# A change to a kernel

A Trainium2 kernel in Tile for eight cores. Each change is traced through the code before it is run; then its result is given, and at the end why.

## The inputs

From the reference program:

~~~python
D_MODEL = 1024
BATCH = 1
SEQ = 1024
DEPTH = 1
N_META = 16
GRID_W = 64
EXPAND = 2
D_MIX = EXPAND * D_MODEL
GLA_WIDTH = D_MIX // 2
GLA_HEADS = 4
GLA_DV = GLA_WIDTH // GLA_HEADS
GLA_DK = GLA_DV // 2
GLA_KEY_WIDTH = GLA_HEADS * GLA_DK
GLA_GATE_RANK = 16
GLA_TAU = 16.0
GLA_CHUNK = 64
NA_WIDTH = D_MIX - GLA_WIDTH
NA_HEAD_DIM = 64
NA_HEADS = NA_WIDTH // NA_HEAD_DIM
NA_WIN_H_MAX = 8
NA_WIN_W = 16
RMS_EPS = 1e-6
IN_SPLIT_WIDTHS = (GLA_KEY_WIDTH, GLA_KEY_WIDTH, GLA_WIDTH, GLA_GATE_RANK, GLA_GATE_RANK, GLA_WIDTH,
                   NA_WIDTH, NA_WIDTH, NA_WIDTH, NA_WIDTH)
D_IN_PROJ = sum(IN_SPLIT_WIDTHS)
kernel_name = "hybrid_gla_natten_meta_encoder"
_drawn_inputs = setup_float32
def setup_float32(seed: int = 0) -> dict:
    key = jax.random.key(0)
    ks = jax.random.split(key, 16)
    f32 = jnp.float32
    nrm = lambda k, s, sc: jax.random.normal(k, s, f32) * sc
    return {
        "x": nrm(ks[0], (BATCH, SEQ, D_MODEL), 1.0),
        "meta_tokens": nrm(ks[1], (N_META, D_MODEL), 1.0),
        "norm_g": 1.0 + nrm(ks[2], (DEPTH, D_MODEL), 0.02),
        "w_in": nrm(ks[3], (DEPTH, D_MODEL, D_IN_PROJ), D_MODEL ** -0.5),
        "w_decay_fwd": nrm(ks[4], (DEPTH, GLA_GATE_RANK, GLA_KEY_WIDTH), GLA_GATE_RANK ** -0.5),
        "b_decay_fwd": nrm(ks[5], (DEPTH, GLA_KEY_WIDTH), 0.1),
        "w_decay_bwd": nrm(ks[6], (DEPTH, GLA_GATE_RANK, GLA_KEY_WIDTH), GLA_GATE_RANK ** -0.5),
        "b_decay_bwd": nrm(ks[7], (DEPTH, GLA_KEY_WIDTH), 0.1),
        "gla_out_norm_g": 1.0 + nrm(ks[8], (DEPTH, GLA_DV), 0.02),
        "q_norm_g": 1.0 + nrm(ks[9], (DEPTH, NA_HEAD_DIM), 0.02),
        "k_norm_g": 1.0 + nrm(ks[10], (DEPTH, NA_HEAD_DIM), 0.02),
        "rpb": nrm(ks[11], (DEPTH, NA_HEADS, 2 * NA_WIN_H_MAX - 1, 2 * NA_WIN_W - 1), 0.02),
        "meta_bias": nrm(ks[12], (DEPTH, NA_HEADS, N_META), 0.02),
        "w_out": nrm(ks[13], (DEPTH, D_MIX, D_MODEL), D_MIX ** -0.5),
    }
def setup_float32(seed=0):
    import zlib
    import numpy as np
    out = dict(_drawn_inputs(seed))
    spreads = {}
    factors = {'norm_g': 3.417,
     'b_decay_fwd': 4.758,
     'b_decay_bwd': 4.898,
     'gla_out_norm_g': 7.612,
     'q_norm_g': 8.0,
     'k_norm_g': 8.0,
     'rpb': 8.0,
     'meta_bias': 8.0}
    for name, (base, spread) in spreads.items():
        noise = np.random.default_rng([zlib.crc32(name.encode()), seed]).standard_normal(out[name].shape)
        drawn = base * np.exp(spread * noise) if base else spread * noise
        out[name] = __import__('jax').numpy.asarray(drawn.astype(out[name].dtype))
    for name, factor in factors.items():
        out[name] = (out[name] * factor).astype(out[name].dtype)
    return out
def setup_inputs():
    return {k: jnp.asarray(v).astype(jnp.bfloat16) for k, v in setup_float32(0).items()}
~~~

## The kernel

This version passes the check below.

~~~python
from contextlib import ExitStack
import ml_dtypes
import numpy as np
import concourse.bass as bass
import concourse.tile as tile
from concourse import mybir
from concourse.libnrt import PhysicalAddress, get_dma_mask_from_physical, logical_to_physical_core_id
from concourse.masks import make_identity
BF = mybir.dt.bfloat16
F32 = mybir.dt.float32
U16 = mybir.dt.uint16
ACT = mybir.ActivationFunctionType
OP = mybir.AluOpType
AX = mybir.AxisListType
NEG = -1.0e30
GROUP = [list(range(8))]
C8 = ("core_a", "core_b", "hbm")
C4 = ("core_a", "core_b")
def input_shard_spec():
    return {
        "w_decay_fwd": (None, None, C4),
        "b_decay_fwd": (None, C4),
        "w_decay_bwd": (None, None, C4),
        "b_decay_bwd": (None, C4),
        "gla_out_norm_g": (None, "hbm"),
        "rpb": (None, C8, None, None),
        "meta_bias": (None, C8, None),
    }
def _na_masks():
    out = np.zeros((2, 3, 128, 440), np.float32)
    for cb in range(2):
        for v, (q0, k0, nr) in enumerate(((0, 0, 8), (4, 0, 11), (12, 8, 8))):
            for qr in range(4):
                r = q0 + qr
                rs = min(max(r - 4, 0), 8)
                for qc in range(32):
                    c = cb * 32 + qc
                    cs = min(max(c - 8, 0), 48)
                    m = np.full((nr, 40), NEG, np.float32)
                    for i in range(nr):
                        if rs <= k0 + i < rs + 8:
                            lo = cs - cb * 24
                            m[i, lo:lo + 16] = 0.0
                    out[cb, v, qr * 32 + 31 - qc, :nr * 40] = m.reshape(-1)
    return out
def _consts():
    blk = np.zeros((128, 128), np.float32)
    blk[:64, :64] = 1.0 / 64
    blk[64:, 64:] = 1.0 / 64
    mf = np.zeros((128, 128), np.float32)
    mb = np.zeros((128, 128), np.float32)
    for j in range(128):
        for i in range(128):
            if i // 64 == j // 64:
                mf[j, i] = float(i >= j)
                mb[j, i] = float(i <= j)
    flip = np.zeros((128, 128), np.float32)
    for q in range(128):
        flip[q // 32 * 32 + 31 - q % 32, q] = 1.0
    rep = np.zeros((128, 128), np.float32)
    for p in range(128):
        rep[p % 32, p] = 1.0
    early = np.concatenate([blk, mf, mb, mf, mb, flip, rep], axis=1)
    return early, _na_masks().transpose(2, 0, 1, 3).reshape(128, -1)
def _rev(ap):
    (p, (st, n)) = ap.ap
    return bass.AP(ap.tensor, ap.offset + (n - 1) * st, [list(p), [-st, n]])
def kernel(tc, ins, outs):
    nc = tc.nc
    V, S, G, T = nc.vector, nc.scalar, nc.gpsimd, nc.tensor
    pid = nc.sync.partition_id()
    x, win, wout = ins["x"][0], ins["w_in"][0], ins["w_out"][0]
    c_early, c_masks = _consts()
    d_early = nc.inline_tensor(c_early.astype(ml_dtypes.bfloat16), name="cearly")
    d_masks = nc.inline_tensor(c_masks.astype(ml_dtypes.bfloat16), name="cmasks")
    d_pad = nc.dram_tensor("rpbpad", [30, 96], BF)
    d_v3 = nc.dram_tensor("v3", [2, 16, 40, 128], BF)
    with tc.sbuf_pool(name="c", bufs=1) as cp, tc.sbuf_pool(name="x", bufs=1) as xp, tc.sbuf_pool(name="r", bufs=2) as rp, ExitStack() as banks:
        S.preload_act_table_set("natural_log_exp_and_others")
        pp = banks.enter_context(tc.psum_pool(name="ps1", bufs=2, reuse_waits="tile"))
        def bank(tag, bufs):
            return lambda: pp.tile([128, 512], F32, name=tag, tag=tag, bufs=bufs)
        mm, yt, acct, tpb = bank("mm", 2), bank("y", 2), bank("u", 2), bank("tp", 2)
        def tpt():
            return tpb()[:].bitcast(BF)
        warm = cp.tile([128, 128], BF, name="warm")
        V.memset(warm[:], 0.0)
        wps = yt()
        for i in range(36):
            T.matmul(wps[:, 0:128], warm[:], warm[:], start=True, stop=True)
        ident = cp.tile([128, 128], BF, name="ident")
        make_identity(nc, ident[:])
        ones = cp.tile([128, 128], BF, name="ones")
        G.memset(ones[:], 1.0)
        mhalf = cp.tile([128, 4], F32, name="mhalf")
        G.memset(mhalf[:], -0.5)
        eps = cp.tile([128, 1], F32, name="eps")
        G.memset(eps[:], 1e-6)
        one = cp.tile([128, 1], F32, name="one")
        G.memset(one[:], 1.0)
        xm = cp.tile([16, 1024], BF, name="xm")
        xt = [xp.tile([128, 1024], BF, name=f"x{t}", offset=2048 * t) for t in range(8)]
        ngB = cp.tile([128, 1024], BF, name="ngB")
        uT = [cp.tile([128, 8, 512], BF, name=f"uT{c}") for c in range(2)]
        uTm = cp.tile([128, 8, 16], BF, name="uTm")
        cearly = cp.tile([128, 7 * 128], BF, name="cearly_s")
        def load_x(t):
            nc.sync.dma_start(out=xt[t][:], in_=x[t * 128:(t + 1) * 128, :])
        W = {}
        def load_w(name, off, n):
            w = cp.tile([128, 8, n], BF, name="w_" + name)
            nc.sync.dma_start(out=w[:], in_=win[:, bass.ds(off, n) if not isinstance(off, int) else slice(off, off + n)].rearrange("(k p) n -> p k n", p=128))
            W[name] = w
        hd = (pid // 2) * 128
        wv = cp.tile([128, 8, 256], BF, name="w_v")
        W["v"] = wv
        def load_v(i, off):
            nc.sync.dma_start(out=wv[:, :, i * 128:(i + 1) * 128], in_=win[:, bass.ds(pid * 128 + off, 128)].rearrange("(k p) n -> p k n", p=128))
        load_x(0)
        nc.sync.dma_start(out=ngB[:], in_=ins["norm_g"][0].unsqueeze(0).to_broadcast([128, 1024]))
        load_x(1)
        load_v(0, 1024)
        load_x(2)
        nc.sync.dma_start(out=xm[:], in_=ins["meta_tokens"][:, :])
        load_v(1, 5152)
        load_x(3)
        load_w("r", 2048, 32)
        load_x(4)
        wd2 = cp.tile([32, 256], BF, name="wd2")
        G.memset(wd2[:], 0.0)
        nc.sync.dma_start(out=wd2[0:16, 0:128], in_=ins["w_decay_fwd"][0])
        nc.sync.dma_start(out=wd2[16:32, 128:256], in_=ins["w_decay_bwd"][0])
        col = cp.tile([128, 6], BF, name="col")
        nc.sync.dma_start(out=col[:, 2:3], in_=ins["b_decay_fwd"][0].unsqueeze(1))
        nc.sync.dma_start(out=col[:, 3:4], in_=ins["b_decay_bwd"][0].unsqueeze(1))
        load_x(5)
        nc.sync.dma_start(out=cearly[:], in_=d_early[:, :])
        load_x(6)
        load_x(7)
        load_w("gk", hd + 512, 128)
        load_w("gq", hd + 0, 128)
        load_w("nk", pid * 128 + 4128, 128)
        load_w("nq", pid * 128 + 3104, 128)
        for i, (nm) in enumerate(("q_norm_g", "k_norm_g")):
            for hh in range(2):
                nc.sync.dma_start(out=col[64 * hh:64 * hh + 64, i:i + 1], in_=ins[nm][0].unsqueeze(1))
        nc.sync.dma_start(out=col[:, 4:5], in_=ins["gla_out_norm_g"][0].unsqueeze(1))
        colf = cp.tile([128, 8], F32, name="colf")
        V.tensor_scalar(colf[:, 2:4], col[:, 2:4], -1.0, None, OP.mult)
        V.tensor_copy(colf[:, 4:5], col[:, 4:5])
        V.tensor_copy(colf[:, 1:2], col[:, 1:2])
        V.tensor_scalar(colf[:, 0:1], col[:, 0:1], 0.125, None, OP.mult)
        wd = cp.tile([128, 2, 128], BF, name="wd")
        rpb_s = cp.tile([30, 96], BF, name="rpb_s")
        G.memset(rpb_s[:], 0.0)
        nc.sync.dma_start(out=rpb_s[:, 32:63], in_=ins["rpb"][0].rearrange("h d j -> (h d) j"))
        nc.sync.dma_start(out=d_pad[:, :], in_=rpb_s[:])
        masks = xp.tile([128, 2, 3, 440], BF, name="masks", offset=0)
        nc.sync.dma_start(out=masks[:].rearrange("p a b c -> p (a b c)"), in_=d_masks[:, :])
        Ub = [[cp.tile([128, 12, 40], BF, name=f"U{h}{cb}") for cb in range(2)] for h in range(2)]
        for h in range(2):
            for cb in range(2):
                for qr in range(4):
                    src = bass.AP(d_pad[:, :].tensor, h * 1440 + (3 - qr) * 96 + 16 - 8 * cb, [[1, 32], [96, 12], [1, 40]])
                    nc.sync.dma_start(out=Ub[h][cb][32 * qr:32 * qr + 32, :, :], in_=src)
        mbt = cp.tile([128, 2, 16], BF, name="mbt")
        nc.sync.dma_start(out=mbt[:].rearrange("p h m -> p (h m)"), in_=ins["meta_bias"][0].rearrange("h m -> (h m)").unsqueeze(0).to_broadcast([128, 32]))
        load_w("ng", pid * 128 + 6176, 128)
        load_w("gg", pid * 128 + 2080, 128)
        wo = cp.tile([128, 16, 1024], BF, name="wo")
        xres = cp.tile([128, 1024], BF, name="xres")
        m01 = cp.tile([128, 512], BF, name="m01")
        G.memset(m01[:], 1.0)
        G.memset(m01[:].rearrange("p (c i) -> p c i", i=64)[:, :, 0:1], 0.0)
        blk = cearly[:, 0:128]
        gmask = cearly[:, 128:640]
        def norm_x(xin, P, alt):
            ss = rp.tile([128, 1], F32, name="ss", bufs=4)
            junk = rp.tile([128, 1024], BF, name="junk", bufs=1)
            S.activation(junk[:P], xin[:], ACT.Square, scale=1.0 / 32, accum_out=ss[:P])
            rs = rp.tile([128, 1], F32, name="rs", bufs=4)
            S.activation(ss[:P], ss[:P], ACT.Ln, bias=eps[:P])
            S.activation(rs[:P], ss[:P], ACT.Exp, scale=-0.5)
            xs = rp.tile([128, 1024], BF, name="xs", bufs=3)
            if alt:
                xg = rp.tile([128, 1024], BF, name="xg", bufs=2)
                G.tensor_tensor(xg[:P], xin[:], ngB[:P], OP.mult)
                V.tensor_scalar(xs[:P], xg[:P], rs[:P], None, OP.mult)
            else:
                V.scalar_tensor_tensor(xs[:P], xin[:], rs[:P], ngB[:P], OP.mult, OP.mult)
            return xs
        def transpose_x(xs, P, outT):
            tp = tpt()
            for k in range(8):
                T.transpose(tp[:, k * 128:k * 128 + P], xs[:P, k * 128:(k + 1) * 128], ident[:P, :P])
            V.tensor_copy(outT, tp[:].rearrange("p (k n) -> p k n", k=8)[:, :, 0:P])
        def fm(name, c):
            ps = mm()
            n = 16 if c == 2 else 512
            u = uTm if c == 2 else uT[c]
            for k in range(8):
                T.matmul(ps[:, :n], W[name][:, k, :], u[:, k, :], start=k == 0, stop=k == 7)
            return ps, n
        knT = [cp.tile([128, n], BF, name=f"kn{i}") for i, n in enumerate((512, 512, 16))]
        qnT = [cp.tile([128, 512], BF, name=f"qn{i}") for i in range(2)]
        def qk_norm(pre, name, c, gcol, out):
            ps, n = pre
            sq = rp.tile([128, 512], BF, name="sq")
            S.activation(sq[:, :n], ps[:, :n], ACT.Square)
            ss = yt()
            T.matmul(ss[:, :n], blk, sq[:, :n], start=True, stop=True)
            l = rp.tile([128, 512], F32, name="gs")
            S.activation(l[:, :n], ss[:, :n], ACT.Ln, bias=eps[:])
            rr = rp.tile([128, 512], F32, name="rr")
            S.activation(rr[:, :n], l[:, :n], ACT.Exp, scale=-0.5)
            if name == "nq":
                for b in range(2):
                    pv = lambda a: a[:, 256 * b:256 * (b + 1)].rearrange("p (r cb c) -> p r cb c", r=4, cb=2)
                    for cb in range(2):
                        V.scalar_tensor_tensor(out[:, 256 * b + 128 * cb:256 * b + 128 * (cb + 1)].rearrange("p (r c) -> p r c", r=4), pv(ps)[:, :, cb, :], gcol, pv(rr)[:, :, cb, :], OP.mult, OP.mult)
            else:
                V.scalar_tensor_tensor(out[:], ps[:, :n], gcol, rr[:, :n], OP.mult, OP.mult)
        gqT = [cp.tile([128, 512], BF, name=f"gq{i}") for i in range(2)]
        gkT = [cp.tile([128, n], BF, name=f"gk{i}") for i, n in enumerate((512, 512, 16))]
        qin = [[cp.tile([128, 512], BF, name=f"qin{d}{i}") for i in range(2)] for d in range(2)]
        kin = [[cp.tile([128, n], BF, name=f"kin{d}{i}") for i, n in enumerate((512, 512, 16))] for d in range(2)]
        kst = [[cp.tile([128, n], BF, name=f"kst{d}{i}") for i, n in enumerate((512, 512, 16))] for d in range(2)]
        adec = [[cp.tile([128, n], F32, name=f"a{d}{i}") for i, n in enumerate((8, 8, 1))] for d in range(2)]
        decays = {}
        def decay_gates(c):
            n = 16 if c == 2 else 512
            u = uTm if c == 2 else uT[c]
            ps = mm()
            for k in range(8):
                j = k % 4
                T.matmul(ps[32 * j:32 * j + 32, :n], W["r"][:, k, :], u[:, k, :], start=k < 4, stop=k >= 4, tile_position=(0, 32 * j))
            rT = rp.tile([128, 512], BF, name="rT")
            S.activation(rT[:, :n], ps[:, :n], ACT.Copy)
            dirs = range(1 if c == 2 else 2)
            y, yc = {}, {}
            decays[c] = y, yc
            for d in dirs:
                y[d] = yt()
                T.matmul(y[d][:, :n], wd[:, d, :], rT[:, :n], start=True, stop=True)
                yc[d] = rp.tile([128, 512], F32, name="yc")
                V.tensor_scalar(yc[d][:, :n], y[d][:, :n], colf[:, 2 + d:3 + d], 40.0, OP.add, OP.min)
                S.activation(yc[d][:, :n], yc[d][:, :n], ACT.Exp)
                S.activation(yc[d][:, :n], yc[d][:, :n], ACT.Ln, bias=one[:])
        def decay_sums(c):
            n = 16 if c == 2 else 512
            y, yc = decays[c]
            for d in range(1 if c == 2 else 2):
                V.scalar_tensor_tensor(yc[d][:, :n], y[d][:, :n], colf[:, 2 + d:3 + d], yc[d][:, :n], OP.add, OP.max)
                gs = rp.tile([128, 512], F32, name="gs")
                if d == 0:
                    V.tensor_tensor_scan(gs[:, :n], m01[:, :n], yc[d][:, :n], 0.0, OP.mult, OP.add)
                else:
                    V.tensor_tensor_scan(_rev(gs[:, :n]), m01[:, :n], _rev(yc[d][:, :n]), 0.0, OP.mult, OP.add)
                decays[d, c] = gs
        def decay_apply(c):
            n = 16 if c == 2 else 512
            for d in range(1 if c == 2 else 2):
                gs = decays[d, c]
                if c == 2:
                    last = gs[:, 15:16]
                else:
                    last = gs[:].rearrange("p (c i) -> p c i", i=64)[:, :, 0 if d else 63]
                S.activation(adec[d][c][:], last, ACT.Exp, scale=-1.0 / 16)
                ei = rp.tile([128, 512], BF, name="ei")
                S.activation(ei[:, :n], gs[:, :n], ACT.Exp, scale=1.0 / 16)
                V.tensor_tensor(kin[d][c][:], gkT[c][:], ei[:, :n], OP.mult)
                if c == 2:
                    V.tensor_scalar(kst[d][c][:], kin[d][c][:], adec[d][c][:], None, OP.mult)
                else:
                    G.tensor_tensor(kst[d][c][:].rearrange("p (c i) -> p c i", i=64), kin[d][c][:].rearrange("p (c i) -> p c i", i=64), adec[d][c][:].unsqueeze(2).to_broadcast([128, 8, 64]), OP.mult)
                if c < 2:
                    e = rp.tile([128, 512], BF, name="e")
                    S.activation(e[:], gs[:], ACT.Exp, scale=-1.0 / 16)
                    V.tensor_tensor(qin[d][c][:], gqT[c][:], e[:], OP.mult)
        def gproj(c):
            ps, n = fm("gk", c)
            S.activation(gkT[c][:], ps[:, :n], ACT.Copy)
            if c < 2:
                ps, n = fm("gq", c)
                S.activation(gqT[c][:], ps[:, :n], ACT.Copy, scale=128 ** -0.5)
        vall = cp.tile([128, 8, 256], BF, name="vall")
        vm = cp.tile([16, 256], BF, name="vm")
        def vproj(t2):
            ps = mm()
            for i in range(2):
                t = 2 * t2 + i
                for k in range(8):
                    T.matmul(ps[:, i * 256:(i + 1) * 256], uT[t // 4][:, k, (t % 4) * 128:(t % 4 + 1) * 128], wv[:, k, :], start=k == 0, stop=k == 7)
            S.activation(vall[:, 2 * t2:2 * t2 + 2, :].rearrange("p a n -> p (a n)"), ps[:], ACT.Copy, scale=0.5)
        E = mybir.EngineType
        with tc.manual_schedule(engines={E.Activation, E.DVE}):
            xs = {0: norm_x(xt[0], 128, 0)}
            for t in range(9):
                if t < 4:
                    for i in range(8):
                        T.matmul(wps[:, 0:128], xt[t][:, 0:128], xt[t][:, 128:256], start=True, stop=True)
                if t < 7:
                    xs[t + 1] = norm_x(xt[t + 1], 128, (t + 1) % 2)
                elif t == 7:
                    xs[8] = norm_x(xm, 16, 0)
                if t < 8:
                    transpose_x(xs[t], 128, uT[t // 4][:, :, (t % 4) * 128:(t % 4 + 1) * 128])
                else:
                    transpose_x(xs[8], 16, uTm[:, :, :])
                if t in (3, 5):
                    vproj((t - 3) // 2)
                if t == 7:
                    decay_gates(0)
                if t == 5:
                    wdp = mm()
                    T.matmul(wdp[:, 0:256], cearly[0:32, 768:896], wd2[:], start=True, stop=True)
                    V.tensor_scalar(wd[:].rearrange("p d n -> p (d n)"), wdp[:, 0:256], -1.0, None, OP.mult)
        AT = [cp.tile([128, 2, 2, 128], BF, name=f"AT{i}") for i in range(4)]
        for a in AT:
            G.memset(a[:], 0.0)
        kTok = [cp.tile([128, 4, 2, 128], BF, name=f"kTok{c}") for c in range(2)]
        kTm = cp.tile([16, 128], BF, name="kTm")
        St = [[cp.tile([128, 128], BF, name=f"S{d}_{c}") for c in range(16)] for d in range(2)]
        def meta_values():
            ps = mm()
            for i in range(2):
                for k in range(8):
                    T.matmul(ps[:, i * 16:(i + 1) * 16], wv[:, k, i * 128:(i + 1) * 128], uTm[:, k, :], start=k == 0, stop=k == 7)
            vmT = rp.tile([128, 32], BF, name="vmT", bufs=1)
            S.copy(vmT[:], ps[:, 0:32])
            tp = tpt()
            for i in range(2):
                T.transpose(tp[:16, i * 128:(i + 1) * 128], vmT[:, i * 16:(i + 1) * 16], ident[:])
            S.activation(vm[:], tp[:16, 0:256], ACT.Copy, scale=0.5)
        def meta_state():
            tp = tpt()
            T.transpose(tp[:16, 0:128], kst[0][2][:], ident[:])
            V.tensor_copy(kTm[:], tp[:16, 0:128])
            um = acct()
            T.matmul(um[:, 0:128], kTm[:], vm[:, 0:128], start=True, stop=True)
            V.tensor_copy(St[0][0][:], um[:, 0:128])
        def token_major_keys(c):
            tp = tpt()
            for t in range(4):
                for d in range(2):
                    T.transpose(tp[:, (t * 2 + d) * 128:(t * 2 + d + 1) * 128], kst[d][c][:, t * 128:(t + 1) * 128], ident[:])
            S.copy(kTok[c][:].rearrange("p t d n -> p (t d n)"), tp[:])
        def intra(t2):
            ps = acct()
            for i in range(2):
                t = t2 * 2 + i
                sl = slice((t % 4) * 128, (t % 4 + 1) * 128)
                for d in range(2):
                    T.matmul(ps[:, (i * 2 + d) * 128:(i * 2 + d + 1) * 128], kin[d][t // 4][:, sl], qin[d][t // 4][:, sl], start=True, stop=True)
            V.copy_predicated(AT[t2][:].rearrange("p t d n -> p (t d n)"), gmask.bitcast(U16), ps[:])
        def updates(d, c):
            us = [acct(), acct()]
            for i in range(4):
                for p in range(2):
                    T.matmul(us[p][:, i * 128:(i + 1) * 128], kTok[c][64 * p:64 * p + 64, i, d, :], vall[64 * p:64 * p + 64, 4 * c + i, 0:128], start=True, stop=True)
            return us
        def state(d, c, us):
            if c == (0 if d else 15):
                return
            uu = us[c % 2][:, (c % 8 // 2) * 128:(c % 8 // 2 + 1) * 128]
            if d and c == 15:
                V.tensor_copy(St[1][14][:], uu)
            else:
                V.scalar_tensor_tensor(St[d][c - 1 if d else c + 1][:], St[d][c][:], adec[d][c // 8][:, c % 8:c % 8 + 1], uu, OP.mult, OP.add)
        def states(d, c):
            us = updates(d, c)
            for j in range(8):
                state(d, 8 * c + (7 - j if d else j), us)
        decay_sums(0)
        gproj(0)
        decay_apply(0)
        decay_gates(1)
        decay_sums(1)
        gproj(1)
        decay_apply(1)
        meta_values()
        gproj(2)
        decay_gates(2)
        decay_sums(2)
        decay_apply(2)
        token_major_keys(0)
        vproj(2)
        vproj(3)
        meta_state()
        states(0, 0)
        intra(0)
        intra(1)
        token_major_keys(1)
        states(1, 1)
        intra(2)
        intra(3)
        states(0, 1)
        V2 = cp.tile([128, 2, 12, 128], BF, name="V2")
        G.memset(V2[0:32, :, 8:12, :], 0.0)
        for cb in range(2):
            for par in range(2):
                nc.sync.dma_start(
                    out=d_v3[cb].rearrange("(t q) c f -> q c t f", q=2)[par],
                    in_=vall[64 * par + 24 * cb:64 * par + 24 * cb + 40, :, 128:256])
        v3f = [d_v3[cb].rearrange("r c f -> (r c) f") for cb in range(2)]
        for cb in range(2):
            for s0, r0, cnt in ((0, 0, 3), (3, 4, 3), (6, 8, 2)):
                nc.sync.dma_start(out=V2[0:120, cb, s0:s0 + cnt, :], in_=v3f[cb][r0 * 40:(r0 + 3 * cnt) * 40, :].rearrange("(g p) f -> p g f", p=120))
            for s0, r0 in ((8, 6), (9, 9), (10, 13), (11, 14)):
                nc.sync.dma_start(out=V2[24:104, cb, s0, :], in_=v3f[cb][r0 * 40:(r0 + 2) * 40, :])
            for s0 in range(8, 12):
                nc.sync.dma_start(out=V2[104:120, cb, s0, :], in_=vm[:, 128:256])
        SLOTS = ((0, 1, 8), (0, 1, 2, 9), (3, 4, 5, 10), (6, 7, 11))
        for i in range(4):
            nc.sync.dma_start(out=wo[:, 4 * i:4 * i + 4, :], in_=wout[512 * i:512 * (i + 1), :].rearrange("(k p) n -> p k n", p=128))
        nc.sync.dma_start(out=xres[:], in_=x[bass.ds(pid * 128, 128), :])
        qk = [("nk", 0), ("nq", 0), ("nk", 1), ("nq", 1), ("nk", 2)]
        pre = fm(*qk[0])
        for i, (nm, c) in enumerate(qk):
            cur = pre
            pre = fm(*qk[i + 1]) if i < 4 else None
            qk_norm(cur, nm, c, colf[:, 1:2] if nm == "nk" else colf[:, 0:1], knT[c] if nm == "nk" else qnT[c])
        def silu(ps, out):
            th = rp.tile([128, 512], BF, name="ei")
            S.activation(th[:], ps, ACT.Tanh, scale=0.5)
            V.scalar_tensor_tensor(out, th[:], 1.0, ps, OP.add, OP.mult)
        gates = {(nm, c): cp.tile([128, 512], BF, name=f"s{nm}{c}") for nm in ("gg", "ng") for c in range(2)}
        for nm in ("gg", "ng"):
            for c in range(2):
                ps, _ = fm(nm, c)
                S.copy(gates[nm, c][:], ps[:])
        states(1, 0)
        for nm in ("gg", "ng"):
            for c in range(2):
                silu(gates[nm, c][:], gates[nm, c][:])
        B = {}
        for v, (nr, k0) in enumerate(((8, 4), (11, 0), (8, 0))):
            for cb in range(2):
                for h in range(2):
                    b = cp.tile([128, nr * 40 + 16], BF, name=f"B{v}{cb}{h}")
                    G.tensor_tensor(b[:, :nr * 40], Ub[h][cb][:, k0:k0 + nr, :].rearrange("p r c -> p (r c)"), masks[:, cb, v, :nr * 40], OP.add)
                    G.tensor_copy(b[:, nr * 40:], mbt[:, h, :])
                    B[v, cb, h] = b
        banks.close()
        pp = banks.enter_context(tc.psum_pool(name="ps3", bufs=2, reuse_waits="tile"))
        spt, mm, acct, tpb = bank("sp", 3), bank("g", 2), bank("ob", 1), bank("tp", 2)
        sendg = cp.tile([128, 8, 130], BF, name="sendg")
        gotg = cp.tile([128, 8, 130], BF, name="gotg")
        sendn = cp.tile([128, 8, 128], BF, name="sendn")
        gotn = cp.tile([128, 8, 128], BF, name="gotn")
        def gla_out(c):
            gs = gates["gg", c]
            o = mm()
            for i in range(4):
                t = c * 4 + i
                for d in range(2):
                    T.matmul(o[:, i * 128:(i + 1) * 128], vall[:, t, 0:128], AT[t // 2][:, t % 2, d, :], start=d == 0, stop=False, skip_group_check=True)
                for p in range(2):
                    ch = 2 * t + p
                    sl = slice((i * 2 + p) * 64, (i * 2 + p + 1) * 64)
                    T.matmul(o[:, sl], St[0][ch][:], qin[0][c][:, sl], start=False, stop=ch == 15, skip_group_check=True)
                    if ch < 15:
                        T.matmul(o[:, sl], St[1][ch][:], qin[1][c][:, sl], start=False, stop=True, skip_group_check=True)
            sq = rp.tile([128, 512], BF, name="sq")
            S.activation(sq[:], o[:], ACT.Square)
            V.scalar_tensor_tensor(sendg[:, 4 * c:4 * c + 4, 0:128], o[:].rearrange("p (t n) -> p t n", t=4), colf[:, 4:5], gs[:].rearrange("p (t n) -> p t n", t=4), OP.mult, OP.mult)
            ssp = mm()
            for i in range(4):
                T.matmul(ssp[:, i:i + 1], sq[:, i * 128:(i + 1) * 128], ones[:, 0:1], start=True, stop=True)
            V.tensor_copy(sendg[:, 4 * c:4 * c + 4, 128], ssp[:, 0:4])
            V.tensor_tensor(sendg[:, 4 * c:4 * c + 4, 129], ssp[:, 0:4], sendg[:, 4 * c:4 * c + 4, 128], OP.subtract)
        def kap(h, r0, nr, cb):
            out = []
            r = r0
            while r < r0 + nr:
                c = r // 8
                n = min(r0 + nr, 8 * c + 8) - r
                out.append((r - r0, n, knT[c][64 * h:64 * h + 64, :].rearrange("p (r w) -> p r w", w=64)[:, r - 8 * c:r - 8 * c + n, 24 * cb:24 * cb + 40]))
                r += n
            return out
        BLK = ((0, 8, 0), (0, 11, 1), (4, 11, 1), (8, 8, 2))
        blk_state = {}
        item_P = {}
        def na_scores(b, x4):
            cb, h = x4 // 2, x4 % 2
            k0, nr, v = BLK[b]
            n = nr * 40
            if x4 == 0:
                blk_state[b] = (rp.tile([128, 4], F32, name="sm", bufs=2), acct())
            q = qnT[b // 2][64 * h:64 * h + 64, (b % 2 * 2 + cb) * 128:(b % 2 * 2 + cb + 1) * 128]
            sp = spt()
            T.matmul(sp[:, :n + 16], cearly[:, 640:768], B[v, cb, h][:], start=True, stop=False, skip_group_check=True)
            for off, cnt, ka in kap(h, k0, nr, cb):
                T.matmul(sp[:, off * 40:(off + cnt) * 40], q, ka, start=False, stop=False, skip_group_check=True)
            T.matmul(sp[:, n:n + 16], q, knT[2][64 * h:64 * h + 64, :], start=False, stop=True, skip_group_check=True)
            nm = rp.tile([128, 1], F32, name="nm", bufs=4)
            V.tensor_reduce(nm[:], sp[:, :n + 16], AX.X, OP.max, negate=True)
            P = rp.tile([128, 456], BF, name="P", bufs=4)
            S.activation(P[:, :n + 16], sp[:, :n + 16], ACT.Exp, bias=nm[:], accum_out=blk_state[b][0][:, x4:x4 + 1])
            item_P[b, x4] = P
        def na_values(b, x4):
            cb, h = x4 // 2, x4 % 2
            n = BLK[b][1] * 40
            slots = SLOTS[b]
            g = len(slots)
            P = item_P[b, x4]
            sm, ob = blk_state[b]
            tp = tpt()
            for i in range(g):
                c0 = 120 * i if i < g - 1 else n + 16 - 120
                T.transpose(tp[:120, i * 128:(i + 1) * 128], P[:, c0:c0 + 120], ident[:])
            PT = rp.tile([128, 4, 128], BF, name="PT", bufs=4)
            (S.copy if x4 % 2 else V.tensor_copy)(PT[:120, :g, :].rearrange("p g n -> p (g n)"), tp[:120, :g * 128])
            for i, sl in enumerate(slots):
                T.matmul(ob[:, x4 * 64:(x4 + 1) * 64], PT[:120, i, :], V2[:120, cb, sl, h * 64:(h + 1) * 64], start=i == 0, stop=i == g - 1)
            if x4 < 3:
                return
            tpo = ob[:, 256:384].bitcast(BF)
            rc = rp.tile([128, 4], F32, name="rc", bufs=2)
            V.reciprocal(rc[:], sm[:])
            og = rp.tile([128, 256], BF, name="og")
            V.tensor_tensor(og[:].rearrange("p (h n) -> p h n", h=4), ob[:, 0:256].rearrange("p (h n) -> p h n", h=4), rc[:].unsqueeze(2).to_broadcast([128, 4, 64]), OP.mult)
            for cb in range(2):
                T.transpose(tpo[:, cb * 128:(cb + 1) * 128], og[:, cb * 128:(cb + 1) * 128], ident[:])
            dst = sendn[:, 2 * b:2 * b + 2, :].rearrange("p a n -> p (a n)").rearrange("p (r cb c) -> p cb r c", r=4, cb=2)
            gv = gates["ng", b // 2][:, (b % 2) * 256:(b % 2) * 256 + 256].rearrange("p (r cb c) -> p cb r c", r=4, cb=2)
            V.tensor_tensor(dst, tpo[:, 0:256].rearrange("p (cb r c) -> p cb r c", cb=2, r=4), gv, OP.mult)
        gla_out(0)
        gla_out(1)
        with tc.collective(replica_groups=GROUP, shared_outs=[gotg[:]], sems=1) as cc:
            inc = cc.remote_dma_broadcast_einops(gotg[:], sendg[:], remote_sem=cc.sems[0], rearrange="R p S f -> S p R f")
            cc.wait_inc(cc.sems[0], inc, acquire=[gotg[:]])
        items = [(b, x4) for b in range(4) for x4 in range(4)]
        na_scores(*items[0])
        na_scores(*items[1])
        for i in range(16):
            if i + 2 < 16:
                na_scores(*items[i + 2])
            na_values(*items[i])
        sh = rp.tile([128, 4], F32, name="sh", bufs=1)
        V.tensor_reduce(sh[:], gotg[:].rearrange("p (h e) n -> p h e n", e=2)[:, :, :, 128:130], AX.XY, OP.add)
        V.tensor_scalar(sh[:], sh[:], 4.0 / 256, 1e-6, OP.mult, OP.add)
        rh = rp.tile([128, 4], F32, name="rh", bufs=1)
        G.tensor_tensor(rh[:], sh[:], mhalf[:], OP.pow)
        dg = rp.tile([128, 4, 128], BF, name="e")
        for h in range(4):
            V.tensor_scalar(dg[:, h, :], ident[:], rh[:, h:h + 1], None, OP.mult)
        R = mm()
        T.matmul(R[:], ones[:], dg[:].rearrange("p h n -> p (h n)"), start=True, stop=True)
        gn = rp.tile([128, 4, 2, 128], BF, name="xs", bufs=3)
        V.tensor_tensor(gn[:], gotg[:].rearrange("p (h e) n -> p h e n", e=2)[:, :, :, 0:128], R[:].rearrange("p (h n) -> p h n", h=4).unsqueeze(2).to_broadcast([128, 4, 2, 128]), OP.mult)
        with tc.collective(replica_groups=GROUP, shared_outs=[gotn[:]], sems=1) as cc:
            inc = cc.remote_dma_broadcast_einops(gotn[:], sendn[:], remote_sem=cc.sems[0], rearrange="R p S f -> S p R f")
            cc.wait_inc(cc.sems[0], inc, acquire=[gotn[:]])
        NQ = 4
        qw = 1024 // NQ
        allr = [xp.tile([128, 8, qw], BF, name=f"allr{i}", offset=16 * qw * i) for i in range(NQ)]
        res = [cp.tile([128, qw], BF, name=f"res{i}") for i in range(NQ)]
        accs = [mm(), mm()]
        for nh in range(2):
            cs = slice(nh * 512, (nh + 1) * 512)
            for k in range(8):
                T.matmul(accs[nh][:], gn[:, k // 2, k % 2, :], wo[:, k, cs], start=k == 0, stop=False, skip_group_check=True)
        for q in range(NQ):
            cs = slice(q * qw, (q + 1) * qw)
            a = accs[q // 2][:, (q % 2) * qw:(q % 2 + 1) * qw]
            for r in range(8):
                T.matmul(a, gotn[:, r, :], wo[:, 8 + r, cs], start=False, stop=r == 7, skip_group_check=True)
            V.tensor_tensor(res[q][:], a, xres[:, cs], OP.add)
        dst = outs[0][0].rearrange("(r p) f -> p r f", p=128)
        with tc.collective(replica_groups=GROUP, shared_outs=[a[:] for a in allr], sems=NQ) as cc:
            for arm in tc.SwitchCoreId([E.Pool, E.SP], n=128):
                rank = arm.logical % 8
                phys = [logical_to_physical_core_id(arm.logical - rank + r, arm.node_id_4, trn_type="TRN2") for r in range(8)]
                masks = [get_dma_mask_from_physical(phys[r], phys[0]) for r in range(8)]
                to = PhysicalAddress.from_phys(phys[0], node_id=arm.node_id_4)
                if rank == 0:
                    cc.wait_entry_barrier(synchronizes=[a[:] for a in allr])
                for q in range(NQ):
                    cs = slice(q * qw, (q + 1) * qw)
                    if rank == 0:
                        cc.wait_inc(cc.sems[q], sum(m.bit_count() for m in masks[1:]), acquire=[allr[q][:]])
                        nc.sync.dma_start(out=dst[:, 0, cs], in_=res[q][:])
                        nc.sync.dma_start(out=dst[:, 1:8, cs], in_=allr[q][:, 1:8, :])
                    else:
                        cc.remote_dma(allr[q][:, rank, :], res[q][:], remote_sem=cc.sems[q], pid=to.pnc, routing_id=to.rid, dma_engine_mask=masks[rank])
~~~

## The check

Each version is built for the chip and then run in the instruction-level simulator with its race detector on. The run must end, and the outputs must be finite and agree with the reference within bounds. A version can fail by a data race, a semaphore race, a deadlock, NaN or inf, wrong values, a read of memory that it has not written, or a refusal by the build. The simulator fills memory that was never written with NaN and refuses most reads of bytes that still belong to an earlier tile. Tile gives a tile its slot at its first write; tiles of one tag take their slots in the order in which the code first writes them, while other ready work may be reordered; a deadlock over slots is found when the kernel is built.

## Change 1, to the kernel above

~~~diff
--- before.py
+++ after.py
@@ -194,8 +194,8 @@
             for k in range(8):
                 T.transpose(tp[:, k * 128:k * 128 + P], xs[:P, k * 128:(k + 1) * 128], ident[:P, :P])
             V.tensor_copy(outT, tp[:].rearrange("p (k n) -> p k n", k=8)[:, :, 0:P])
-        def fm(name, c):
-            ps = mm()
+        def fm(name, c, new=None):
+            ps = (new or mm)()
             n = 16 if c == 2 else 512
             u = uTm if c == 2 else uT[c]
             for k in range(8):
@@ -427,7 +427,7 @@
         gates = {(nm, c): cp.tile([128, 512], BF, name=f"s{nm}{c}") for nm in ("gg", "ng") for c in range(2)}
         for nm in ("gg", "ng"):
             for c in range(2):
-                ps, _ = fm(nm, c)
+                ps, _ = fm(nm, c, tpb)
                 S.copy(gates[nm, c][:], ps[:])
         states(1, 0)
         for nm in ("gg", "ng"):
@@ -533,25 +533,30 @@
         items = [(b, x4) for b in range(4) for x4 in range(4)]
         na_scores(*items[0])
         na_scores(*items[1])
-        for i in range(16):
-            if i + 2 < 16:
-                na_scores(*items[i + 2])
+        for i in range(8):
+            na_scores(*items[i + 2])
             na_values(*items[i])
-        sh = rp.tile([128, 4], F32, name="sh", bufs=1)
-        V.tensor_reduce(sh[:], gotg[:].rearrange("p (h e) n -> p h e n", e=2)[:, :, :, 128:130], AX.XY, OP.add)
-        V.tensor_scalar(sh[:], sh[:], 4.0 / 256, 1e-6, OP.mult, OP.add)
-        rh = rp.tile([128, 4], F32, name="rh", bufs=1)
-        G.tensor_tensor(rh[:], sh[:], mhalf[:], OP.pow)
-        dg = rp.tile([128, 4, 128], BF, name="e")
-        for h in range(4):
-            V.tensor_scalar(dg[:, h, :], ident[:], rh[:, h:h + 1], None, OP.mult)
-        R = mm()
-        T.matmul(R[:], ones[:], dg[:].rearrange("p h n -> p (h n)"), start=True, stop=True)
-        gn = rp.tile([128, 4, 2, 128], BF, name="xs", bufs=3)
-        V.tensor_tensor(gn[:], gotg[:].rearrange("p (h e) n -> p h e n", e=2)[:, :, :, 0:128], R[:].rearrange("p (h n) -> p h n", h=4).unsqueeze(2).to_broadcast([128, 4, 2, 128]), OP.mult)
-        with tc.collective(replica_groups=GROUP, shared_outs=[gotn[:]], sems=1) as cc:
-            inc = cc.remote_dma_broadcast_einops(gotn[:], sendn[:], remote_sem=cc.sems[0], rearrange="R p S f -> S p R f")
-            cc.wait_inc(cc.sems[0], inc, acquire=[gotn[:]])
+        with tc.manual_schedule(engines={E.DVE}):
+            for i in range(8, 16):
+                if i + 2 < 16:
+                    na_scores(*items[i + 2])
+                na_values(*items[i])
+                if i == 12:
+                    sh = rp.tile([128, 4], F32, name="sh", bufs=1)
+                    V.tensor_reduce(sh[:], gotg[:].rearrange("p (h e) n -> p h e n", e=2)[:, :, :, 128:130], AX.XY, OP.add)
+                    V.tensor_scalar(sh[:], sh[:], 4.0 / 256, 1e-6, OP.mult, OP.add)
+                    rh = rp.tile([128, 4], F32, name="rh", bufs=1)
+                    G.tensor_tensor(rh[:], sh[:], mhalf[:], OP.pow)
+                    dg = rp.tile([128, 4, 128], BF, name="e")
+                    for h in range(4):
+                        V.tensor_scalar(dg[:, h, :], ident[:], rh[:, h:h + 1], None, OP.mult)
+                    R = mm()
+                    T.matmul(R[:], ones[:], dg[:].rearrange("p h n -> p (h n)"), start=True, stop=True)
+                    gn = rp.tile([128, 4, 2, 128], BF, name="xs", bufs=3)
+                    V.tensor_tensor(gn[:], gotg[:].rearrange("p (h e) n -> p h e n", e=2)[:, :, :, 0:128], R[:].rearrange("p (h n) -> p h n", h=4).unsqueeze(2).to_broadcast([128, 4, 2, 128]), OP.mult)
+                    with tc.collective(replica_groups=GROUP, shared_outs=[gotn[:]], sems=1) as cc:
+                        inc = cc.remote_dma_broadcast_einops(gotn[:], sendn[:], remote_sem=cc.sems[0], rearrange="R p S f -> S p R f")
+                        cc.wait_inc(cc.sems[0], inc, acquire=[gotn[:]])
         NQ = 4
         qw = 1024 // NQ
         allr = [xp.tile([128, 8, qw], BF, name=f"allr{i}", offset=16 * qw * i) for i in range(NQ)]
~~~

### Trace

1. Hunks in order.
 - `fm` gains `new=None` and takes its bank with `(new or mm)()`. It touches tag "mm" or whichever bank maker is passed.
 - The gate loop calls `fm(nm, c, tpb)`: the four gate projections move from tag "mm" to tag "tp" of pool "ps1" (2 slots).
 - The value/score loop is split into i = 0..7 outside and i = 8..15 inside `tc.manual_schedule(engines={E.DVE})`.
 - The GLA normalisation (`sh`, `rh`, `dg`, `R`, `gn`) and the second collective (`sendn` to `gotn`) move from after the loop into `if i == 12:`. They touch tags "sh", "rh", "e", "g", "xs" and the buffers `gotg`, `sendn`, `gotn`.

2. `fm` with `tpb`. At that call `tpb` is still the "ps1" maker; it is rebound only after `banks.close()`. `tpb()` returns a [128, 512] F32 tile, and the bitcast is done only in `tpt`. The matmul therefore writes `ps[:, :512]`, 2 KiB, exactly one bank, as the Trainium skill's PSUM page allows. The reader is `S.copy(gates[nm, c][:], ps[:])`, and ScalarE may read PSUM. The other callers pass no third argument and keep `mm`. Legal.

3. Does moving to "tp" close a slot cycle? Four gate tiles are first written in turn over two slots. Each is freed by its own `S.copy`, which needs only that tile's matmuls. Earlier "tp" tiles come from `token_major_keys`, `meta_state`, `meta_values` and `transpose_x`, each with its reader straight after. `states(1, 0)` uses tag "u", not "tp". A tile's release depends on no later tile. No cycle.

 Start flags: k = 0 has `start=True` on the full width, so any bits left in the bank are cleared. The bank's previous BF contents are overwritten on all 128 partitions. Closed.

4. Loop split, first part. i = 0 calls `na_scores(items[2])`, `na_values(items[0])`; i = 7 calls `na_scores(items[9])`, `na_values(items[7])`. Since i + 2 is at most 9, the dropped guard is harmless. The second part keeps `if i + 2 < 16`: at i = 13 item 15 is scored; at 14 and 15 nothing is. All sixteen items are scored and valued once, in the old relative order.

5. DVE in written order for i = 8..15: can it stall on itself? At i = 8 the DVE stream is the `tensor_reduce` of item 10, then the PT copy of item 8 (x4 = 0, so VectorE). Tag "sp" has three slots: item 10 needs the slot of item 7, freed by the exp of item 7, which precedes. Tag "P" has four slots: item 10 reuses item 6's, freed by the transposes of `na_values(items[6])`. Tag "ob" has one slot: block 3's tile is made at `na_scores(items[12])`, i = 10, but its first write is the value matmul of item 12, after the block 2 output multiply in `na_values(items[11])` at i = 11. That agrees with DVE order. Closes.

6. Normalisation at i = 12. `gotg` arrives through the first collective, which is written before the loop and acquired by `acquire=[gotg[:]]`. `sh` is reduced on VectorE, `rh` comes from GpSimd with SBUF operands only, `dg` takes tag "e", and `R` takes tag "g" after `o` and `ssp` of both `gla_out` calls, whose readers come earlier. `gn` has one PSUM input, `R`, and one SBUF input, within the one-PSUM-input rule of the Trainium skill's PSUM page. `accs` later takes two "g" slots; `R` is freed by `gn`, written before. DVE waits here for the pow and the matmul, and neither needs a later DVE instruction. The names `sh`, `gn` are Python locals of the kernel, still bound at `accs`, since i = 12 occurs.

7. The moved collective. Its call reads the whole buffer:
 `cc.remote_dma_broadcast_einops(gotn[:], sendn[:], ...)`.
 Its only writer is in `na_values` past `if x4 < 3: return`:
 `dst = sendn[:, 2 * b:2 * b + 2, :]...` followed by `V.tensor_tensor(dst, tpo..., gv, OP.mult)`.
 Which items have run when the collective is written? `items` is ordered with b outer, x4 inner, so item i is (i // 4, i % 4). Item 3 = (0, 3) writes slots 0:2; item 7 = (1, 3) writes 2:4; item 11 = (2, 3) writes 4:6; item 15 = (3, 3) writes 6:8. At i = 12 the last value call is item 12 = (3, 0), which returns at `if x4 < 3`. So 0:6 are written and 6:8 are not.

8. Does another line supply `sendn[:, 6:8, :]`? `sendn` is created by `cp.tile([128, 8, 128], BF, name="sendn")`. The code has no memset of it, and `xm`, `masks` and the offset-placed tiles are in other tiles or in pool `xp`. `cp` has `bufs=1` and the name "sendn" occurs once. So those 2 × 128 BF elements per partition, 512 bytes, have no writer before the send.

9. Could the scheduler put the item 15 write before the send? The code writes the send at i = 12 and the write at i = 15. Tile tracks accesses in that order, so the pair is a write after a read: the later VectorE write is made to wait for the send. A reordering cannot turn it into read after write. The DVE manual schedule also keeps item 15's multiply after the VectorE instructions of the i = 12 block. Is the indentation perhaps outside the `if`? `with tc.collective(...)` stands in the same column as `sh = ...`, under `if i == 12:`; after it comes `NQ = 4` at function level. It is inside, and no second broadcast of `sendn` follows.

10. Consequence downstream. Every core sends two unwritten slots, and `gotn` rows carry them: the matmul `T.matmul(a, gotn[:, r, :], wo[:, 8 + r, cs], ...)` takes `gotn` for all r. The `rearrange="R p S f -> S p R f"` has the slot index S select the destination core, so cores with slots 6 and 7 would receive the unfilled data from all eight senders. With NaN fill, `res` on those cores would be NaN and the final outputs too. The read itself comes before any of that.

11. Remaining place: semaphores. The collective still has one semaphore, one `inc` and one `wait_inc`, entered once on each core, at i = 12 only. Nothing in the printed lines ties its wait to item 15, since only the later writes wait on the read. No cycle is shown; whether the builder treats a collective within a manual schedule specially is not printed.

12. Weighing. The gate banks, slot order and normalisation close. The send at i = 12 of all of `sendn`, whose slots 6:8 are first written by item 15, is certain on every schedule and on every core. The first fault forecast is a read of never-written memory; NaN in the outputs is the same fault seen later, the second possibility.

Verdict before the run: it reads memory that it has not written, or goes out of bounds (chance of passing: 3 in 100).

### Result

The version read memory that it had not written, or went out of bounds.

~~~text
concourse.bass_interp.WorkerFailure: Worker process crashed during simulation: 1 (exit code 1), 2 (exit code 1), 3 (exit code 1), 5 (exit code 1), 6 (exit code 1), 7 (exit code 1), 8 (exit code 1)
Worker 1 raised RuntimeError: Attempt to read data for sbuf tensor sendn_1146 (id: 218) accessed memory that's uninitialized
(The other workers' errors are in this exception's `raised`, and on stderr.)
~~~

## Trying a fix

Steps 7 to 9 found this fault: the message's tensor `sendn_1146` is `sendn`, read by the broadcast at i = 12 before item 15 fills slots 6:8. The repair must send once, after item 15; leaving the loop does that and keeps the early normalisation.

~~~diff
--- before.py
+++ after.py
@@ -555,7 +555,7 @@
                     gn = rp.tile([128, 4, 2, 128], BF, name="xs", bufs=3)
                     V.tensor_tensor(gn[:], gotg[:].rearrange("p (h e) n -> p h e n", e=2)[:, :, :, 0:128], R[:].rearrange("p (h n) -> p h n", h=4).unsqueeze(2).to_broadcast([128, 4, 2, 128]), OP.mult)
-                    with tc.collective(replica_groups=GROUP, shared_outs=[gotn[:]], sems=1) as cc:
-                        inc = cc.remote_dma_broadcast_einops(gotn[:], sendn[:], remote_sem=cc.sems[0], rearrange="R p S f -> S p R f")
-                        cc.wait_inc(cc.sems[0], inc, acquire=[gotn[:]])
+        with tc.collective(replica_groups=GROUP, shared_outs=[gotn[:]], sems=1) as cc:
+            inc = cc.remote_dma_broadcast_einops(gotn[:], sendn[:], remote_sem=cc.sems[0], rearrange="R p S f -> S p R f")
+            cc.wait_inc(cc.sems[0], inc, acquire=[gotn[:]])
         NQ = 4
         qw = 1024 // NQ
~~~

Written after both the loop and the manual block, the broadcast follows all four writers of `sendn`, so slots 0:8 are filled before it reads. Its semaphore count and buffers are unchanged, and no space is added. The remaining risk is a wait cycle around the normalisation, which the first fault could have hidden (a deadlock over slots would have been found when the kernel was built); the tags "e", "g", "sp" and "ob" close on paper, and neither the pow nor the matmul needs a later VectorE instruction, so it weighs little. Chance of passing: 90 in 100.

The patched version passed the check.

The run confirms that one broadcast written after item 15 passes, with the gate banks, the split loop, the VectorE order and the normalisation at i = 12 kept; it was not run on a chip. The patch cures the fault. It gives up the change's early send. The kept hunks passed together; none was tested alone.

## Why change 1 failed

The rule comes from the code and the message: a broadcast must be written after the last writer of what it reads. A write that stands later in the code is ordered behind the read, so no schedule can save the send. Before the change the send stood after the whole loop, behind item 15, and that place protected it.

The values would be wrong on a chip too: the code would send stale bytes in place of the attention output for the last two token tiles.

The trace in hindsight. Step 7 decided it, by listing which items pass `if x4 < 3: return`; steps 8 and 9 closed the ways out (another writer, a reordering), and all three hold. The first result settles that the builder took the collective inside the manual schedule, which step 11 had left open, and that the run reached the send. The NaN outputs of step 10 were not reached, since the read itself was refused. The patched version passed with the rest of the change in place, which agrees with step 12 that the gate banks, slot order and normalisation close.

To carry over. When a send is moved from after a loop into one of its trips, list which trips write each slot of the buffer it reads, and check that the last of them comes before the send.
